# A change to a kernel

A Trainium2 kernel in raw Bass. Each change is traced through the code before it is run; then its result is given, and at the end why.

## The inputs

From the reference program:

~~~python
D_MODEL = 1024
BATCH = 1
SEQ = 1024
DEPTH = 1
DEC_BATCH = 8
DEC_SEQ = 16
PAST_LEN = 512
CHUNK = 64
Q_BLOCK = 128
EPS = 1e-6
M_HEAD_DIM = 64
M_INNER = D_MODEL
M_HEADS = M_INNER // M_HEAD_DIM
M_GROUPS = 4
M_HPG = M_HEADS // M_GROUPS
M_STATE = 128
CONV_W = 4
CONV_DIM = M_INNER + 2 * M_GROUPS * M_STATE
SB_HEAD_DIM = 64
SB_HEADS = D_MODEL // SB_HEAD_DIM
SB_WIDTH = SB_HEADS * SB_HEAD_DIM
SB_SCALE = SB_HEAD_DIM ** -0.5
D_FF = -(-8 * D_MODEL // (3 * 256)) * 256
PLE_DIM = 256
OFF_Z = 0
OFF_XBC = OFF_Z + M_INNER
OFF_DT = OFF_XBC + CONV_DIM
OFF_Q = OFF_DT + M_HEADS
OFF_K = OFF_Q + SB_WIDTH
OFF_V = OFF_K + SB_WIDTH
OFF_GA = OFF_V + SB_WIDTH
OFF_GB = OFF_GA + D_MODEL
IN_COLS = OFF_GB + D_MODEL
kernel_name = "ssd_stickbreaking_gated_hybrid_step"
~~~

The reference program's inputs, by name, type and shape:

~~~text
x_prompt: float32 [1, 1024, 1024]
x_sample: float32 [8, 16, 1024]
cache_k: float32 [1, 8, 16, 512, 64]
cache_v: float32 [1, 8, 16, 512, 64]
state_conv: float32 [1, 8, 3, 2048]
state_ssm: float32 [1, 8, 16, 64, 128]
p_prompt: float32 [1, 1, 1024, 256]
p_sample: float32 [1, 8, 16, 256]
norm_mix_g: float32 [1, 1024]
w_in: float32 [1, 1024, 8208]
conv_w: float32 [1, 4, 2048]
conv_b: float32 [1, 2048]
dt_bias: float32 [1, 16]
a_log: float32 [1, 16]
d_skip: float32 [1, 16]
mnorm_g: float32 [1, 1024]
w_a: float32 [1, 1024, 1024]
w_b: float32 [1, 1024, 1024]
w_out: float32 [1, 1024, 1024]
norm_ffn_g: float32 [1, 1024]
w_gate: float32 [1, 1024, 2816]
w_up: float32 [1, 1024, 2816]
w_down: float32 [1, 2816, 1024]
norm_ple_g: float32 [1, 1024]
w_ple_gate: float32 [1, 1024, 1024]
w_ple: float32 [1, 256, 1024]
final_norm_g: float32 [1024]
~~~

## The kernel

This version passes the check below. Parts that the changes do not touch are left out, as marked.

~~~python
import numpy as np
from collections import namedtuple
from contextlib import ExitStack
import concourse.bass as bass
from concourse import mybir
from concourse.alu_op_type import AluOpType as ALU
F32 = mybir.dt.float32
F32R = mybir.dt.float32r
BF16 = mybir.dt.bfloat16
ACT = mybir.ActivationFunctionType
ds = bass.ds
D, SEQ, NB, TD, PAST = 1024, 1024, 8, 16, 512
EPS = 1e-6
NEG = -1e30
P = 128
KT = D // P
ROWS = SEQ + NB * TD
RT = ROWS // P
RBN = 384
NRB = ROWS // RBN
PT = SEQ // P
HD, NH, NG, HPG, NS = 64, 16, 4, 4, 128
# ... lines 23 to 28 left out
OFF_DT = OFF_XBC + XBC
OFF_Q = OFF_DT + NH
# ... lines 31 to 36 left out
HEAD = 4
START, DMA_HEAD = 1, 16
V_MIX, V_CW, V_CB, V_MN, V_FFN, V_PLE, V_ALL = 0, 8, 72, 88, 96, 104, 112
# ... lines 40 to 57 left out
def turn_columns(u):
    kind, t, h, s0, n, first = UNITS[u][:6]
    end = SEQ
    if not first:
# ... lines 62 to 65 left out
class WeightStream:
    def __init__(self, S):
        self.S = S
    def load(self, sp, u0, per, i, src):
        S = self.S
        sp.wait_ge(S.lo_done, HEAD + u0 - 1 + i * per)
        dst = S.raw[u0 % 2][:, 0:src.shape[1] * src.shape[2]].rearrange("p (k c) -> p k c", k=src.shape[1])
        sp.dma_start(dst, src).then_inc(S.raw_in[u0 % 2], 16)
    def split_hi(self, act, u0, per, i, last_block, cols=D, home=None):
        S = self.S
        hi = S.w_hi[u0 % 2][:, 0:cols] if home is None else home[0]
        act.wait_ge(S.raw_in[u0 % 2], (u0 // 2 + 1) * 16 + i * (per // 2 * 16))
        if last_block is not None:
            act.wait_ge(S.acc_done, last_block)
        act.activation(hi, S.raw[u0 % 2][:, 0:cols], ACT.Copy).then_inc(S.hi_done, 1)
    def split_lo(self, dve, u0, per, i, last_block, cols=D, home=None):
        S = self.S
        hi, lo = (S.w_hi[u0 % 2][:, 0:cols], S.w_lo[u0 % 2][:, 0:cols]) if home is None else home
        dve.wait_ge(S.hi_done, HEAD + u0 + 1 + i * per)
        if last_block is not None:
            dve.wait_ge(S.acc_done, last_block)
        dve.tensor_tensor(lo, S.raw[u0 % 2][:, 0:cols], hi.bitcast(F32), ALU.subtract).then_inc(S.lo_done, 1)
def product_block(S, pe, slot, acc, rhs, rb, ready, free, kts=KT, more=None, before=None):
    if ready is not None:
        pe.wait_ge(S.lo_done, ready)
    pe.wait_ge(*free)
    hi = S.w_hi[slot][:, 0:kts * P].rearrange("p (k c) -> p k c", k=kts)
    lo = S.w_lo[slot][:, 0:kts * P].rearrange("p (k c) -> p k c", k=kts)
# ... lines 94 to 96 left out
    for k in range(kts):
        if before is not None:
            before(k)
        for w, a in ((hi, a_hi), (hi, a_lo), (lo, a_hi)):
            last = pe.matmul(acc[:, 0:RBN], w[:, k, :], a[:, k, rows],
                             start=(n == 0), stop=(n == 3 * kts - 1 and more is None))
            n += 1
# ... lines 104 to 109 stand in the diff
    dve.tensor_tensor(t, var, out, ALU.mult).then_inc(sem, 1)
    dve.wait_ge(sem, base + 2)
    dve.tensor_tensor(t, t, out, ALU.mult).then_inc(sem, 1)
    dve.wait_ge(sem, base + 3)
# ... lines 114 to 117 left out
def stage_prologue(nc, S, A, first_tiles):
    with ExitStack() as ctx:
        def sb(name, shape, dt=F32):
            return ctx.enter_context(nc.sbuf_tensor(name, shape, dt))
# ... lines 122 to 124 left out
        gain = sb("mix_gain", [P, D])
        vec_rows = sb("vec_rows", [V_ALL, P])
        mean_sq = sb("mean_sq", [P, RT])
# ... lines 128 to 137 stand in the diff
        groups = ((0, 2), (2, 5), (5, RT))
        with nc.Block() as block:
            @block.sync
            def _(sp):
                def rows_in(r):
                    src = A.x_prompt[0, r * P:(r + 1) * P, :] if r < PT else A.x_sample.rearrange("b t d -> (b t) d")
                    sp.dma_start(x_rows[r][:, :], src).then_inc(x_in[r], 16)
# ... lines 145 to 152 stand in the diff
                    n = v.shape[0] // P
                    sp.dma_start(vec_rows[at:at + n, :], v.rearrange("(k p) -> k p", p=P)).then_inc(vec_in, 16)
                sp.dma_start(vec_rows[V_CW:V_CB, :],
# ... lines 156 to 165 stand in the diff
                def link(ins):
                    count[0] += 1
                    ins.then_inc(made, 1)
# ... lines 169 to 174 left out
                fill(S.ident[:, :], 0.0)
                sel(S.ident[:, :], S.ident[:, :], ALU.not_equal, 1.0, 0, [[-1, P]], 1)
# ... lines 177 to 186 left out
                link(pool.tensor_copy(S.ident_b[:, :], S.ident[:, :]))
# ... lines 188 to 199 left out
            def _(act):
                act.nop().then_inc(S.hi_done, HEAD)
                act.nop().then_inc(S.acc_read_a, HEAD)
# ... lines 203 to 215 left out
                def high(r):
                    act.wait_ge(x_t, r + 1)
                    act.activation(S.R0_hi[:, :, r * P:(r + 1) * P], pt[r % 3][:, :, :], ACT.Copy).then_inc(hi_ev, 1)
# ... lines 219 to 224 left out
                for r, later in enumerate(((5,), (6, 7), (8,))):
                    high(r)
                    for m in later:
                        square(m)
# ... lines 229 to 235 stand in the diff
                for s in (S.lo_done, S.acc_read_v, S.tp_drained, S.p_done, S.dve_steps.sem):
                    dve.nop().then_inc(s, HEAD)
                dve.wait_ge(gain_in, 16)
# ... lines 239 to 246 left out
                def low(r):
                    dve.wait_ge(hi_ev, r + 1)
                    cols = slice(r * P, (r + 1) * P)
                    dve.tensor_tensor(S.R0_lo[:, :, cols], pt[r % 3][:, :, :],
                                      S.R0_hi[:, :, cols].bitcast(F32), ALU.subtract).then_inc(lo_ev, 1)
                for g, (r0, r1) in enumerate(groups):
                    factors(g)
                    for r in range(r0, r1):
                        dve.scalar_tensor_tensor(x_rows[r][:, :], x_rows[r][:, :], rstd[:, r:r + 1],
# ... lines 256 to 276 stand in the diff
                        pe.wait_ge(lo_ev, r - 2)
# ... lines 278 to 285 stand in the diff
    for t in range(PT):
        n = (t + 1) * P
        top = max(0, n - n % 512 if n % 512 else n - 512)
        out.append(("p", t, top, n - top, True, top == 0))
# ... lines 290 to 294 left out
DU = double_units()
ND = len(DU)
def units_of(d):
# ... lines 298 to 300 left out
    _, t, s0, n, first, final = DU[d]
    return [("p", t, h, s0, n, first, final) for h in range(2)]
UNITS = [u for d in range(ND) for u in units_of(d)]
# ... lines 304 to 310 left out
TURN_AT = {d + LAG + 1: j for j, d in enumerate(S_AT)}
# ... lines 312 to 332 left out
def block_slot(last, m):
    return next(n for n, at in enumerate(FILL[last]) if any(x[0] == m and x[2] == KT for x in at))
# ... lines 335 to 354 left out
        if last and s in DT_AT:
# ... lines 356 to 364 left out
TP_PAIRS = len(KV) + NTP * (NH // 2 - 1) + len(TP[True])
STAGE_OF = (1, 0, 1, 0, 1, 0, None, None, None, 0, 1, 0)
class Turn:
    def __init__(self, i, par, last=False):
        self.i, self.par, self.last = i, par, last
    def tp(self, ev):
        return HEAD + len(KV) + NTP * self.i + TP[self.last].index(ev) + 1
    def bank_free(self, ev):
# ... lines 373 to 379 stand in the diff
        def sb(name, shape, dt=F32):
            return ctx.enter_context(nc.sbuf_tensor(name, shape, dt))
        sem = S.sem
        q_hi, q_lo = sb("q_hi", [P, ROWS], F32R), sb("q_lo", [P, ROWS], F32R)
# ... lines 384 to 396 left out
        kc_t = sb("k_cache_t", [P, 4, PAST])
        o_t = sb("o_t", [P, ROWS])
        o_s = sb("o_sample", [P, P])
        gate = [sb(f"gate{n}", [P, RBN]) for n in range(2)]
        def bank(name):
            return ctx.enter_context(nc.psum_tensor(name, [P, 512], F32))
        acc = [bank("acc0"), bank("acc1")]
        zb = [bank("z0"), bank("z1")]
        tp = [bank("tp0"), bank("tp1"), bank("tp2")]
        ob = bank("o")
        kc_in, vc_in, o_stored = [sem(f"kc_in{n}") for n in range(4)], sem("vc_in"), sem("o_st")
        kv_stored = [sem(f"kv_st{n}") for n in range(2)]
        gate_stored = [sem(f"gt_st{n}") for n in range(3)]
        raw, mag, rate = [kv_out[0][:, :, :].rearrange("p r c -> p (r c)")[:, a:b]
                          for a, b in ((0, RT * NH), (RT * NH, 2 * RT * NH), (2 * RT * NH, 2 * RT * NH + NH))]
        by_head = [v.rearrange("p (r h) -> p r h", h=NH) for v in (raw, mag)]
# ... lines 413 to 435 left out
        def sync(sp):
# ... lines 437 to 462 left out
            def store_gate(t, rb):
                sp.wait_ge(S.acc_read_a, b_end(t.i, (3 if t.last else 6) + rb))
                sp.dma_start(S.d_gate_a[ds(t.i, 1), :, rb * RBN:(rb + 1) * RBN].rearrange("a p n -> (a p) n"),
                             gate[rb % 2][:, :]).then_inc(gate_stored[rb], 16)
            def weight(t, j):
                if t.last:
                    src = next_tiles[4 + j]
                elif isinstance(t.i, int):
                    src = next_tiles[j]
# ... lines 472 to 477 stand in the diff
                for m in range(3):
                    if j < 2:
                        store_rows(0, 3 * j + m, pre_tp(KV[3 * j + m]))
                S.W.load(sp, u0 + 4 + j, 4, 0, tiles(p, n))
# ... lines 482 to 504 left out
        def tensor(pe):
            def product(block, tile, m, k0, k1):
                a, slot, rb = acc[block % 2], (u0 + tile) % 2, m % 3
                hi, lo = [w[slot][:, :].rearrange("p (k c) -> p k c", k=KT) for w in (S.w_hi, S.w_lo)]
                rows = slice(rb * RBN, (rb + 1) * RBN)
                for k in range(k0, k1):
                    for n, (w, x) in enumerate(((hi, S.R0_hi), (hi, S.R0_lo), (lo, S.R0_hi))):
                        last = pe.matmul(a[:, 0:RBN], w[:, k, :], x[:, k, rows],
                                         start=(k == 0 and n == 0), stop=(k == KT - 1 and n == 2))
                if k1 == KT:
                    last.then_inc(S.acc_done, 1)
            def fill(t, slot):
                for m, k0, k1 in FILL[t.last][slot]:
                    if k0 == 0:
                        pe.wait_ge(S.lo_done, HEAD + u0 + PRE_TILES + 4 * t.i + m // 3 + 1)
                        pe.wait_ge(S.acc_read_a, b_end(t.i, m) - 2)
                    product(b0 + PRE_BLOCKS + m, PRE_TILES + m // 3, m, k0, k1)
            def turn_rows(ev, n, staged, free):
                pe.wait_ge(S.acc_read_a, staged)
# ... lines 524 to 527 left out
                for r in range(3):
                    last = pe.transpose(out[:, r * P:(r + 1) * P], src[:, r * P:(r + 1) * P], S.ident[:, :])
                last.then_inc(S.tp_done, 1)
            def rows_of(t, slot):
                for ev in ROWS_AT[t.last][slot]:
# ... lines 533 to 536 left out
            def cache_t(t, b):
                pe.wait_ge(kc_in[b % 4], 128 * t.i + 64 * (b // 4 + 1))
                out = open_tp(t, ("cache", b))
                for s in range(4):
                    last = pe.transpose(out[:, s * P:(s + 1) * P], kc[:, b % 4, s, :, :].rearrange("p h d -> p (h d)"), S.ident[:, :])
                last.then_inc(S.tp_done, 1)
            def scores(t, d):
                pe.wait_ge(S.gg_done, HEAD + NU * t.i + 2 * d)
                if DU[d][0] == "p":
                    _, r, s0, n, first, final = DU[d]
                    if first and r % 3 == 0:
                        pe.wait_ge(packed, 6 * t.i + 3 + r // 3 + 1)
                    cut = s0 + n > r * P
                    for m, (q, k) in enumerate(((q_hi, k_hi), (q_lo, k_hi), (q_hi, k_lo))):
# ... lines 551 to 573 left out
            def transposes(t, d):
                for u in (2 * d, 2 * d + 1):
# ... lines 576 to 579 left out
                    for c in range(n // P):
                        src = w[:, c:PAST:4] if kind == "old" else w[:, c * P:(c + 1) * P]
                        last = pe.transpose(out[:, c * P:(c + 1) * P], src, S.ident[:, :])
                    last.then_inc(S.tp_done, 1)
            def values(t, d):
# ... lines 585 to 588 left out
                if DU[d][0] == "p":
                    _, r, s0, n, first, final = DU[d]
                    if first:
                        pe.wait_ge(S.o_read, HEAD + NO * t.i + o_bank(d))
                    for c in range(n // P):
                        for h, w in enumerate((w0, w1)):
                            last = pe.matmul(o[64 * h:64 * h + 64, 0:P],
                                             v_rows[t.par][:, s0 // P + c, 64 * h:64 * h + 64], w[:, c, :],
                                             start=(first and c == 0), stop=(final and c == n // P - 1))
# ... lines 598 to 608 left out
            def turn_o(t, j):
                pe.wait_ge(S.o_read, HEAD + NO * t.i + O_BANKS.index(("s", j)) + 1)
                out = open_tp(t, ("o", j))
                pe.transpose(out[:, 0:P], o_s[:, :], S.ident[:, :]).then_inc(S.tp_done, 1)
            def dt_rows(t):
                pe.wait_ge(S.acc_read_a, b_end(t.i, 2))
                out = open_tp(t, ("dt", 0))
                for r in range(RT):
                    last = pe.transpose(out[:, 32 * r:32 * r + 32], S.dt_t[0:32, r * P:(r + 1) * P], S.ident[0:32, 0:32])
                last.then_inc(S.tp_done, 1)
            def dt_totals(t):
                pe.wait_ge(dt_dve, 4)
                out = open_tp(t, ("dt", 1))
                n, n0 = PT * NH, RT * NH
# ... lines 623 to 628 left out
                                     S.same_batch[:, 0:P:TD], start=True, stop=True)
                last.then_inc(S.tp_done, 1)
            def pre_rows(m):
# ... lines 632 to 640 stand in the diff
                for s in range(STEPS):
                    if s < ND:
                        scores(t, s)
# ... lines 644 to 657 left out
        def scalar(act):
            def evict_qk(src, buf, kind, rb, par):
# ... lines 660 to 669 left out
                act.activation(buf[:, :], src, ACT.Copy).then_inc(S.acc_read_a, 1)
            def pre_block(m):
                act.wait_ge(S.acc_done, pre_end(m))
                src, buf = acc[(b0 + m) % 2][:, 0:RBN], stage[m % 2]
# ... lines 674 to 678 left out
                if m // 3 == 1:
                    act.activation(buf[:, :], src, ACT.Copy).then_inc(S.acc_read_a, 1)
                else:
                    evict_qk(src, buf, "q" if m >= 6 else "k", m % 3, 0)
            def copy_block(t, m):
                act.wait_ge(S.acc_done, b_end(t.i, m))
                src = acc[(b0 + PRE_BLOCKS + m) % 2][:, 0:RBN]
                kind, rb, n = "kvgq"[m // 3], m % 3, 6 * (t.i + 1)
                if kind == "g":
# ... lines 688 to 693 left out
                    act.activation(gate[rb % 2][:, :], src, ACT.Sigmoid).then_inc(S.acc_read_a, 1)
# ... lines 695 to 705 left out
                if kind == "v":
                    act.activation(buf[:, :], src, ACT.Copy).then_inc(S.acc_read_a, 1)
                else:
                    evict_qk(src, buf, kind, rb, 1 - t.par)
            def last_block(t, m):
# ... lines 711 to 713 left out
                act.wait_ge(S.acc_done, b_end(t.i, m))
                rb = m % 3
                act.activation(S.dt_t[:, rb * RBN:(rb + 1) * RBN], acc[(b0 + PRE_BLOCKS + m) % 2][:, 0:RBN], ACT.Copy)\
                   .then_inc(S.acc_read_a, 1)
            def copy_block_gate(t, rb):
                act.wait_ge(S.acc_done, b_end(t.i, 3 + rb))
# ... lines 720 to 725 left out
                act.activation(gate[rb % 2][:, :], acc[(b0 + PRE_BLOCKS + 3 + rb) % 2][:, 0:RBN], ACT.Sigmoid)\
                   .then_inc(S.acc_read_a, 1)
# ... lines 728 to 786 left out
        def vector(dve):
            def low(buf, kind, rb, par, staged):
                cols = slice(rb * RBN, (rb + 1) * RBN)
                dve.wait_ge(S.acc_read_a, staged)
                hi, lo = (q_hi, q_lo) if kind == "q" else (k_hi[par], k_lo[par])
                dve.tensor_tensor(lo[:, cols], buf[:, :], hi[:, cols].bitcast(F32), ALU.subtract).then_inc(packed, 1)
# ... lines 793 to 830 left out
            def over_tiles(v):
                return v.unsqueeze(1).to_broadcast([P, RT, NH])
            def logits(t):
                dve.wait_ge(S.tp_done, t.tp(("dt", 0)))
                for n, per in enumerate((KV0, KV1)):
                    dve.wait_ge(kv_stored[n], DMA_HEAD + N * per)
                src = tp[TP[t.last].index(("dt", 0)) % 3]
                dve.tensor_tensor(by_head[0], src[:, 0:32 * RT].rearrange("p (r c) -> p r c", c=32)[:, :, 0:NH],
# ... lines 839 to 841 left out
            def step_sizes():
# ... lines 843 to 849 left out
                dve.tensor_copy(S.dt_t[:, 0:D].rearrange("p (h d) -> p h d", h=NH),
                                S.dta[:, PT, :].unsqueeze(2).to_broadcast([P, NH, HD])).then_inc(dt_dve, 1)
            def totals(t):
                n = RT * NH
# ... lines 854 to 864 left out
            def scan(t, u):
                n, first = UNITS[u][4:6]
# ... lines 867 to 869 left out
                if first:
# ... lines 871 to 873 left out
                lf = left[left_of(u)]
                k = keep[u % 2]
                dve.tensor_tensor_scan(rev(lf, c0, c1), rev(k, 0, n), rev(k, 0, n),
                                       lf[:, c1:c1 + 1], ALU.mult, ALU.bypass).then_inc(S.p_done, 1)
# ... lines 878 to 883 stand in the diff
                if 1 <= m <= 6:
                    drain_rows(0, 0, KV[m - 1], tp[(m - 1) % 2], pre_tp(KV[m - 1]))
                if m % 3 == 2:
                    S.W.split_lo(dve, u0 + 2 + m // 3, 4, 0, pre_end(m))
            for t in turns(dve.Fori):
                for s in range(STEPS):
# ... lines 890 to 908 left out
                    for m in BLOCKS_AT[t.last][s]:
                        if not t.last and m // 3 in (0, 3):
                            low(stage[STAGE_OF[m]], "kvgq"[m // 3], m % 3, 1 - t.par, b_end(t.i, m))
                        if m % 3 == 2:
                            S.W.split_lo(dve, u0 + PRE_TILES + 2 + m // 3, 4, t.i, b_end(t.i, m))
# ... lines 914 to 934 left out
def stage_ssd(nc, S, A, b0, ba0, u0, t0, tiles, next_tiles):
    BPI, PER = 24, 8
    HC = HPG * HD
    with ExitStack() as ctx:
        def sb(name, shape, dt=F32):
            return ctx.enter_context(nc.sbuf_tensor(name, shape, dt))
        def bank(name):
            return ctx.enter_context(nc.psum_tensor(name, [P, 512], F32))
# ... lines 943 to 969 left out
        acc = [bank("sacc1"), bank("sacc0")][::-1]
# ... lines 971 to 982 left out
        S.y_stored = y_st
# ... lines 984 to 1055 left out
        def tensor(pe):
# ... lines 1057 to 1059 left out
            def product(i, n):
                product_block(S, pe, (u0 + n // 3) % 2, acc[n % 2], rhs, n % 3,
                              HEAD + u0 + PER * i + n // 3 + 1,
                              (S.acc_read_a, HEAD + ba0 + BPI * i + n - 1))
# ... lines 1064 to 1187 left out
        def scalar(act):
# ... lines 1189 to 1191 left out
            def copy_block(i, n):
                act.wait_ge(S.acc_done, b_end(i, n))
# ... lines 1194 to 1214 left out
                ins.then_inc(S.acc_read_a, 1)
# ... lines 1216 to 1223 left out
            def z_sig(i, q):
                act.wait_ge(silu_done, START + 4 * i + 4)
                act.wait_ge(silu_z, START + 2 * i + q)
                act.wait_ge(S.acc_read_a, a_end(i, 14 + 3 * q))
                act.activation(sg[:, :], zt[:, q, :], ACT.Sigmoid).then_inc(sg_done, 1)
            def gb_sig(i, q):
                act.wait_ge(S.acc_read_a, a_end(i, 20 + 3 * q))
# ... lines 1231 to 1277 left out
        def vector(dve):
# ... lines 1279 to 1299 left out
            def conv(i, m):
                q = SSD_ORDER[m]
                dve.wait_ge(S.acc_read_a, a_end(i, 3 * m + 2))
# ... lines 1303 to 1400 left out
            dve.wait_ge(S.acc_done, b_end(0, 0))
# ... lines 1402 to 1471 left out
def tools(nc, S, ctx, tag):
    def sb(name, shape, dt=F32):
        return ctx.enter_context(nc.sbuf_tensor(f"{tag}_{name}", shape, dt))
    def bank(name):
        return ctx.enter_context(nc.psum_tensor(f"{tag}_{name}", [P, 512], F32))
    def sem(name):
        return S.sem(f"{tag}_{name}")
    return sb, bank, sem
# ... lines 1480 to 1495 left out
def stage_attention_out(nc, S, A, ctx, b0, bv0, u0, tiles, next_tiles):
    sb, bank, sem = tools(nc, S, ctx, "a")
# ... lines 1498 to 1501 left out
    acc = S.bank[0:6]
# ... lines 1503 to 1505 left out
    hi_done, lo_done = sem("hi"), sem("lo")
    S.part_stored, S.y_split = stored, lo_done
    def sync(sp):
        for s in stored:
            sp.nop().then_inc(s, DMA_HEAD)
        def source(src, m, j):
            sp.wait_ge(lo_done, m - 1)
# ... lines 1513 to 1515 left out
        for m in range(KT):
            if m >= 4:
                sp.wait_ge(lo_done, m - 3)
# ... lines 1519 to 1532 left out
    def tensor(pe):
        for j in range(2):
            pe.wait_ge(S.lo_done, HEAD + u0 + j + 1)
        parts = [[w[(u0 + j) % 2][:, :].rearrange("p (k c) -> p k c", k=KT) for w in (S.w_hi, S.w_lo)]
                 for j in range(2)]
        for k in range(KT):
            pe.wait_ge(lo_done, k + 1)
            for n in range(6):
                hi, lo = parts[n // 3]
# ... lines 1542 to 1544 left out
                if k == KT - 1:
                    last.then_inc(S.acc_done, 1)
# ... lines 1547 to 1550 left out
    def scalar(act):
# ... lines 1552 to 1554 left out
        with act.Fori(0, KT // 2) as i:
            for j in range(2):
                act.wait_ge(src_in[j], 16 * (KT // 4 + 1) + 16 * i)
                act.activation(flat_tile(S.R0_hi, 2 * i + j), src_t[j][:, :], ACT.Copy).then_inc(hi_done, 1)
                S.W.split_hi(act, u0 + j + 2, 2, i, HEAD + b0 + 6 * i + 3 * j + 3)
    def vector(dve):
        for m in range(KT):
# ... lines 1562 to 1564 left out
            dve.tensor_tensor(S.R1_lo[:, m, :], first_src[m % 4][:, :], S.R1_hi[:, m, :].bitcast(F32),
                              ALU.subtract).then_inc(lo_done, 1)
        with dve.Fori(0, KT // 2) as i:
            for n in range(6):
# ... lines 1569 to 1572 left out
                dve.wait_ge(S.acc_done, HEAD + b0 + 6 * i + n + 1)
                dve.tensor_tensor(out[j][:, rb_cols(n % 3)], acc[n][:, 0:RBN], gate[j][:, rb_cols(n % 3)],
                                  ALU.mult).then_inc(S.acc_read_v, 1)
                if n % 3 == 1:
                    dve.wait_ge(hi_done, 2 * i + KT + j + 1)
                    dve.tensor_tensor(flat_tile(S.R0_lo, 2 * i + j), src_t[j][:, :],
                                      flat_tile(S.R0_hi, 2 * i + j).bitcast(F32), ALU.subtract)\
                       .then_inc(lo_done, 1)
# ... lines 1581 to 1583 left out
def stage_merge(nc, S, A, ctx, b0, bv0, u0, tiles, next_tiles):
    sb, bank, sem = tools(nc, S, ctx, "b")
# ... lines 1586 to 1588 left out
    acc = S.bank[0:6]
    gate_in = [sem("gate_in0"), sem("gate_in1")]
    hi_done, sum_done, lo_done = sem("hi"), sem("sum"), sem("lo")
    S.merged = lo_done
    def sync(sp):
# ... lines 1594 to 1596 left out
        def work(i, j, last):
            if not last:
                sp.wait_ge(lo_done, 6 * i + 3 * j + 3)
# ... lines 1600 to 1621 left out
    def vector(dve):
        def low(i, n):
# ... lines 1624 to 1626 left out
            dve.tensor_tensor(S.R1_lo[:, d, cols].rearrange("p a n -> p (a n)"), part[j][:, cols],
                              S.R1_hi[:, d, cols].rearrange("p a n -> p (a n)").bitcast(F32),
                              ALU.subtract).then_inc(lo_done, 1)
        with dve.Fori(0, KT // 2) as i:
            for n in range(6):
# ... lines 1632 to 1634 left out
                dve.wait_ge(S.acc_done, HEAD + b0 + 6 * i + n + 1)
# ... lines 1636 to 1644 left out
def stage_out(nc, S, A, ctx, b0, bv0, u0, tiles, next_tiles):
    sb, bank, sem = tools(nc, S, ctx, "c")
# ... lines 1647 to 1650 left out
    acc = S.bank[0:6]
    x_in, stored = [sem("x_in0"), sem("x_in1")], [sem("st0"), sem("st1")]
    S.x_stored = stored
# ... lines 1654 to 1656 left out
    S.first_x = first_x
# ... lines 1658 to 1663 left out
    hi_done, lo_done, sq_done, ss_done, col_done, zeroed = (
        sem("hi"), sem("lo"), sem("sq"), sem("ss"), sem("col"), sem("zeroed"))
    S.hf_split, S.x_squares = lo_done, ss_done
# ... lines 1667 to 1678 left out
        def block(i, n, before=None):
# ... lines 1680 to 1712 left out
    def vector(dve):
        dve.nop().then_inc(lo_done, START)
        dve.memset(S.ss[:, :], 0.0).then_inc(zeroed, 1)
        with dve.Fori(0, KT // 2) as i:
            dve.wait_ge(hi_done, START + 6 * i)
            dve.wait_ge(lo_done, START + 6 * i)
            dve.tensor_copy(gcol[:, :], S.vec[:, ds(V_FFN + 2 * i, 2)]).then_inc(col_done, 1)
            dve.wait_ge(col_done, i + 1)
            for n in range(6):
# ... lines 1722 to 1725 left out
                dve.wait_ge(S.acc_done, HEAD + b0 + 6 * i + n + 1)
                dve.tensor_copy(xs[j][:, cols], acc[n][:, 0:RBN]).then_inc(S.acc_read_v, 1)
                dve.wait_ge(hi_done, START + 6 * i + n + 1)
                d = ds(2 * i + j, 1)
                dve.scalar_tensor_tensor(S.R0_lo[:, d, cols].rearrange("p a n -> p (a n)"), xs[j][:, cols],
                                         gcol[:, j:j + 1],
                                         S.R0_hi[:, d, cols].rearrange("p a n -> p (a n)").bitcast(F32),
                                         ALU.mult, ALU.subtract).then_inc(lo_done, 1)
# ... lines 1734 to 1749 left out
def stage_ffn(nc, S, A, ctx, own, b0, bv0, u0, next_tiles):
    N = FT // 2
    sb, bank, sem = tools(nc, S, ctx, "f")
# ... lines 1753 to 1758 left out
    sb, bank, sem = tools(nc, S, own, "f")
    first_emb = [sb(f"first_emb_{n}", [P, 2 * P], F32R)[:, :] for n in ("hi", "lo")]
# ... lines 1761 to 1763 left out
    first_gate_w = [sb(f"first_gate_{n}", [P, D], F32R)[:, :] for n in ("hi", "lo")]
    squares = gs + sg
    acc, sums = S.bank[0:6], S.bank[6:8]
    x_in = sem("x_in")
    p_in, pt_done, phi_done, plo_done = sem("p_in"), sem("pt"), sem("phi"), sem("plo")
    sum_done, var_done, root_done = sem("sum"), sem("var"), sem("root")
    sg_done, hi_done, sq_done, xg_done = sem("sg"), sem("hi"), sem("sq"), sem("xg")
# ... lines 1771 to 1773 left out
    S.f = Store()
    S.f.rstd, S.f.gs, S.f.sg, S.f.p_hi, S.f.p_lo = rstd, gs, sg, p_hi, p_lo
    S.f.first_gate, S.f.first_emb = first_gate_w, first_emb
    S.f.plo_done, S.f.ss_done, S.f.xg_done = plo_done, ss_done, xg_done
# ... lines 1778 to 1783 left out
    def slot(part, n):
# ... lines 1785 to 1788 left out
    def sync(sp):
        for s in S.x_stored:
            sp.wait_ge(s, DMA_HEAD + 16 * KT // 2)
        sp.wait_ge(S.acc_done, HEAD + b0)
# ... lines 1793 to 1804 left out
    def tensor(pe, first_gate, first_emb_block):
        def up(i, part, n, before=None):
# ... lines 1807 to 1812 left out
        def down(i):
            for n in range(24):
# ... lines 1815 to 1818 left out
                pe.wait_ge(S.lo_done, HEAD + u0 + 4 + 6 * (i - 1) + (0 if final else 2) + half + 1)
# ... lines 1820 to 1832 left out
                last.then_inc(S.acc_done, 1)
# ... lines 1834 to 1883 left out
    def scalar(act):
# ... lines 1885 to 1890 left out
        def highs(i, k):
            for rb in range(3):
                act.wait_ge(hid_done, 6 * i + 3 * k + rb + 1)
                if k == 0 and rb == 0 and not (isinstance(i, int) and i == 0):
                    act.wait_ge(S.acc_done, HEAD + b0 + blk(i, "down", 24))
                act.activation(act_hi[:, k, rb_cols(rb)], hid[k][:, rb_cols(rb)], ACT.Copy).then_inc(hi_done, 1)
        split(u0 + 2, 2, 0, HEAD + b0 + 3)
        for rb in range(NRB):
# ... lines 1899 to 1925 left out
        for d in range(KT):
            for rb in range(3):
# ... lines 1928 to 1931 left out
                act.activation(S.R0_hi[:, d, rb_cols(rb)], x[:, d, rb_cols(rb)], ACT.Copy,
                               scale=S.vec[:, V_PLE + d:V_PLE + d + 1]).then_inc(hi_done, 1)
# ... lines 1934 to 1942 left out
    def vector(dve):
        def gate_up(i, part, k):
            for rb in range(3):
                n = blk(i, part, rb)
                dve.wait_ge(S.acc_done, HEAD + b0 + n + 1)
# ... lines 1948 to 1951 left out
            for rb in range(3):
# ... lines 1953 to 1955 left out
                dve.wait_ge(S.acc_done, HEAD + b0 + n + 1)
# ... lines 1957 to 1976 left out
        def down(i, final=False):
            b = HEAD + b0 + 12 + 36 * (i - 1) + (0 if final else 6)
            for n in range(24):
                d, rb = n // 3, n % 3
                dve.wait_ge(S.acc_done, b + n + 1)
# ... lines 1982 to 2009 left out
        for rb in range(NRB):
# ... lines 2011 to 2013 left out
        for rb in range(NRB):
# ... lines 2015 to 2056 left out
def stage_end(nc, S, A, ctx, b0, bv0, u0):
    sb, bank, sem = tools(nc, S, ctx, "p")
# ... lines 2059 to 2062 left out
    last_gate = [sb(f"last_gate_{n}", [P, D], F32R)[:, :] for n in ("hi", "lo")]
    last_emb = [sb(f"last_emb_{n}", [P, 2 * P], F32R)[:, :] for n in ("hi", "lo")]
# ... lines 2065 to 2081 left out
    def product(pe, a, hi, lo, rhs, rb, kts, k0=0, k1=None):
        k1 = kts if k1 is None else k1
        wh, wl = [w[:, 0:kts * P].rearrange("p (k c) -> p k c", k=kts) for w in (hi, lo)]
        for k in range(k0, k1):
            for m, (w, r) in enumerate(((wh, rhs[0]), (wh, rhs[1]), (wl, rhs[0]))):
                last = pe.matmul(a[:, 0:RBN], w[:, k, :], r[:, k, rb_cols(rb)],
                                 start=(k == 0 and m == 0), stop=(k == kts - 1 and m == 2))
        if k1 == kts:
            last.then_inc(S.acc_done, 1)
    def first_gate(pe, k, banks, free):
        for rb in range(NRB):
            if k == 0:
                pe.wait_ge(S.lo_done, HEAD + u0 + 1)
# ... lines 2095 to 2097 left out
    def first_emb_block(pe, rb):
        if rb == 0:
            pe.wait_ge(plo_done, 6)
            pe.wait_ge(S.lo_done, HEAD + u0 + 2)
        pe.wait_ge(S.acc_read_v, HEAD + bv0 - 2 + rb)
        product(pe, embs[rb], *f.first_emb, (p_hi, p_lo), rb, 2)
    def sync(sp):
        sp.wait_ge(S.acc_done, HEAD + b0)
# ... lines 2106 to 2115 left out
    def tensor(pe):
        for rb in range(NRB):
# ... lines 2118 to 2122 left out
        def emb_block(i, rb, free):
            pe.wait_ge(S.lo_done, HEAD + u0 + 2 * i + 2)
# ... lines 2125 to 2127 left out
        with pe.Fori(1, ND2) as i:
            for rb in range(NRB):
                pe.wait_ge(S.lo_done, HEAD + u0 + 2 * i + 1)
# ... lines 2131 to 2134 left out
        def turn(r, k0=0, k1=KT):
# ... lines 2136 to 2147 left out
        for rb in range(NRB):
            for e in range(4):
                hi, lo, u = last_weights(e)
                pe.wait_ge(S.lo_done, HEAD + u + 1)
# ... lines 2152 to 2163 left out
        for rb in range(NRB):
# ... lines 2165 to 2188 left out
        for rb in range(NRB):
# ... lines 2190 to 2202 left out
    def vector(dve):
        dve.nop().then_inc(mul_done, START)
        for rb in range(NRB):
# ... lines 2206 to 2208 left out
        def scaled(m, a, g, rb, done=None):
            dve.wait_ge(S.acc_done, HEAD + b0 + (m + 1 if done is None else done))
            dve.tensor_tensor(g[:, :], a[:, 0:RBN], rstd[:, rb_cols(rb)], ALU.mult).then_inc(S.acc_read_v, 1)
        def added(m, a, g, e, sig, xv):
            dve.wait_ge(S.acc_done, HEAD + b0 + m + 1)
# ... lines 2214 to 2221 left out
        for rb in range(NRB):
# ... lines 2223 to 2255 left out
        for rb in range(NRB):
            m, rows = 6 * ND2 + 4 * rb, range(3 * rb - 3, 3 * rb) if rb else ()
            dve.wait_ge(mul_done, START + 3 * ND2 + 2 * rb)
            scaled(m, S.bank[0], gs[0], rb)
            added(m + 1, S.bank[1], gs[0], emb[0], 3 * ND2 + 2 * rb + 1, x[:, ND2, rb_cols(rb)])
# ... lines 2261 to 2264 left out
            scaled(m + 2, S.bank[0], gs[1], rb)
            for r in rows[1:2]:
                row_out(r)
            added(m + 3, S.bank[1], gs[1], emb[1], 3 * ND2 + 2 * rb + 2, x[:, ND2 + 1, rb_cols(rb)])
# ... lines 2269 to 2280 left out
def hybrid_step(nc, A):
    S = Store()
    with ExitStack() as ctx:
        def sb(name, shape, dt=F32):
            return ctx.enter_context(nc.sbuf_tensor(name, shape, dt))
        def sem(name):
            return ctx.enter_context(nc.semaphore(name))
        S.sem = sem
        S.W = WeightStream(S)
        def dram(name):
            return nc.dram_tensor(name, (KT, P, ROWS), F32).ap()
        S.d_gate_a, S.d_gate_b, S.d_o, S.d_y, S.d_part, S.d_x = [
            dram(n) for n in ("s_gate_a", "s_gate_b", "s_o", "s_y", "s_attention_part", "s_x")]
        S.acc_done, S.acc_read_a, S.acc_read_v = sem("acc_done"), sem("acc_read_a"), sem("acc_read_v")
        S.hi_done, S.lo_done, S.raw_in = sem("w_hi_done"), sem("w_lo_done"), [sem("raw_in0"), sem("raw_in1")]
        S.z_done, S.tp_done, S.av_done = sem("z_done"), sem("tp_done"), sem("av_done")
        S.kk_done, S.gg_done, S.o_read = sem("keep_done"), sem("grab_done"), sem("o_read")
        S.tp_drained, S.p_done, S.pw_done = sem("tp_drained"), sem("left_done"), sem("weights_done")
        S.dve_steps = Steps(sem("dve_steps"))
        S.raw = [sb(f"w_raw{n}", [P, D]) for n in range(2)]
        S.w_hi = [sb(f"w_hi{n}", [P, D], F32R) for n in range(2)]
        S.w_lo = [sb(f"w_lo{n}", [P, D], F32R) for n in range(2)]
        S.R0_hi, S.R0_lo = sb("operand0_hi", [P, KT, ROWS], F32R), sb("operand0_lo", [P, KT, ROWS], F32R)
        S.ident, S.ones = sb("ident", [P, P]), sb("ones", [P, P])
        S.ident_b, S.mask_p = sb("ident_bf16", [P, P], BF16), sb("mask_prompt", [P, P], BF16)
        S.mask_s = [sb(f"mask_sample{n}", [P, P], BF16) for n in range(2)]
        S.tri, S.tri_s, S.same_batch = sb("tri", [P, P]), sb("tri_sample", [P, P]), sb("same_batch", [P, P])
        S.vec = sb("vectors", [P, V_ALL])
        S.dt_bias, S.a_log, S.d_heads, S.d_chan = sb("dt_bias", [P, NH]), sb("a_log", [P, NH]), sb("d_heads", [P, NH]), sb("d_chan", [P, KT])
        S.heads = sb("head_values", [P, 5, RT, NH])
        S.dt, S.dta, S.dsum, S.dt_end, S.chunk_decay = [S.heads[:, n, :, :] for n in range(5)]
        S.batch_decay = sb("batch_decay", [P, KT, NB])
        w_in, w_a, w_b, w_out = A.w_in[0], A.w_a[0], A.w_b[0], A.w_out[0]
        def pair_tiles(i, j):
            return wsrc(w_in, (OFF_K, OFF_V, OFF_GA, OFF_Q)[j] + i * P)
# ... lines 2316 to 2320 left out
            return lambda i, j: wsrc(w, (2 * i + j) * P)
        a_t, b_t, c_t = by_two(w_a), by_two(w_b), by_two(w_out)
        first = [pair_tiles(0, 0), pair_tiles(0, 1), pair_tiles(0, 3), pair_tiles(1, 0)]
        ssd_first = [ssd_tiles(0, j) for j in range(4)]
        up_first = [wsrc(w, f * P) for f in range(2) for w in (A.w_gate[0], A.w_up[0])]
        def four(t):
            return [t(0, 0), t(0, 1), t(1, 0), t(1, 1)]
        with ExitStack() as tmp:
            S.tmp = tmp.enter_context(nc.sbuf_tensor("mask_tmp", [P, P], F32))
            stage_prologue(nc, S, A, first)
        dt_tile = wsrc(w_in, OFF_DT)
        u = b = ba = bv = 0
# ... lines 2333 to 2339 stand in the diff
        edges = ExitStack()
        S.stream = edges.enter_context(nc.sbuf_tensor("stream", [P, 4, XP_COLS], F32))
        ssd = stage_ssd(nc, S, A, b, ba, u, t0, ssd_tiles, four(b_t))
        with nc.Block() as block:
            @block.sync
            def _(sp):
                pairs_part.sync(sp)
                ssd.sync(sp)
            @block.tensor
            def _(pe):
                pairs_part.tensor(pe)
                ssd.tensor(pe)
            @block.scalar
            def _(act):
                pairs_part.scalar(act)
                ssd.scalar(act)
            @block.vector
            def _(dve):
                pairs_part.vector(dve)
                ssd.vector(dve)
            @block.gpsimd
            def _(pool):
                pairs_part.gpsimd(pool)
                ssd.gpsimd(pool)
        u, b = u + 8 * NG, b + 8 * NRB * NG
        with ExitStack() as banks, ExitStack() as late:
            with ExitStack() as end:
                S.pair = [end.enter_context(nc.psum_tensor(f"banks{n}", [P, 1024], F32)) for n in range(4)]
            S.bank = [banks.enter_context(nc.psum_tensor(f"bank{n}", [P, 512], F32)) for n in range(8)]
            tiles, blocks = KT, KT * NRB
            with ExitStack() as two:
                S.R1_hi = two.enter_context(nc.sbuf_tensor("operand1_hi", [P, KT, ROWS], F32R))
                S.R1_lo = two.enter_context(nc.sbuf_tensor("operand1_lo", [P, KT, ROWS], F32R))
                S.spare = two.enter_context(nc.sbuf_tensor("spare", [P, 2, ROWS], F32))
                attention = stage_attention_out(nc, S, A, two, b, bv, u, b_t, four(a_t))
                merge = stage_merge(nc, S, A, two, b + blocks, bv + blocks, u + tiles, a_t, four(c_t))
                out = stage_out(nc, S, A, two, b + 2 * blocks, bv + 2 * blocks, u + 2 * tiles, c_t, up_first)
            u, b, bv = u + 3 * tiles, b + 3 * blocks, bv + 3 * blocks
            edges.close()
            S.p_hi = late.enter_context(nc.sbuf_tensor("p_hi", [P, 2, ROWS], F32R))
            S.p_lo = late.enter_context(nc.sbuf_tensor("p_lo", [P, 2, ROWS], F32R))
            S.x_t = late.enter_context(nc.sbuf_tensor("x_t", [P, KT, ROWS], F32))
            with ExitStack() as own:
# ... lines 2383 to 2422 left out
_OUTS = [((1, SEQ, D), "y_prompt"), ((NB, TD, D), "y_sample"),
         ((1, 1, NH, SEQ, HD), "new_k_prompt"), ((1, 1, NH, SEQ, HD), "new_v_prompt"),
         ((1, 1, 3, XBC), "new_conv_prompt"), ((1, 1, NH, HD, NS), "new_ssm_prompt"),
# ... lines 2426 to 2433 left out
    arrays, A = {}, Store()
# ... lines 2435 to 2437 left out
        A.__dict__[name] = nc.dram_tensor(f"in_{name}", a.shape, _mybir.dt.from_np(a.dtype), kind="ExternalInput").ap()
    for shape, name in _OUTS:
        A.__dict__[name] = nc.dram_tensor(f"out_{name}", shape, _mybir.dt.float32, kind="ExternalOutput").ap()
# ... lines 2441 to 2443 left out
~~~

## The check

Each version is built for the chip and then run in the instruction-level simulator with its race detector on. The run must end, and the outputs must be finite and agree with the reference within bounds. A version can fail by a data race, a semaphore race, a deadlock, NaN or inf, wrong values, a read of memory that it has not written, or a refusal by the build. The simulator fills memory that was never written with NaN and refuses most reads of bytes that still belong to an earlier tile.

## Change 1, to the kernel above

~~~diff
--- before.py
+++ after.py
@@ -104,6 +104,14 @@
     if more is not None:
         last = more()
     last.then_inc(S.acc_done, 1)
+def first_product(S, pe, acc, slot, rb, k0, k1):
+    hi, lo = [w[slot][:, :].rearrange("p (k c) -> p k c", k=KT) for w in (S.w_hi, S.w_lo)]
+    for k in range(k0, k1):
+        for n, (w, x) in enumerate(((hi, S.R0_hi), (hi, S.R0_lo), (lo, S.R0_hi))):
+            last = pe.matmul(acc[:, 0:RBN], w[:, k, :], x[:, k, rb * RBN:(rb + 1) * RBN],
+                             start=(k == 0 and n == 0), stop=(k == KT - 1 and n == 2))
+    if k1 == KT:
+        last.then_inc(S.acc_done, 1)
 def inverse_root(dve, var, root, t, out, sem, base):
     dve.reciprocal(out, root).then_inc(sem, 1)
     dve.wait_ge(sem, base + 1)
@@ -128,10 +136,11 @@
         var, root, newton, rstd = [sb(f"mix_{n}", [P, RT]) for n in ("var", "root", "newton", "rstd")]
         mask_f = sb("mask_f", [P, 64])
         mask_g = sb("mask_g", [P, 64])
+        acc = [ctx.enter_context(nc.psum_tensor(f"first_acc{n}", [P, 512], F32)) for n in range(2)]
         pt = [ctx.enter_context(nc.psum_tensor(f"x_t{n}", [P, KT, P], F32)) for n in range(3)]
-        pv = ctx.enter_context(nc.psum_tensor("vec_t", [P, V_ALL], F32))
         vec_in, par_in, gain_in = sem("vec_in"), sem("par_in"), sem("gain_in")
         x_in = [sem(f"x_in{n}") for n in range(RT)]
+        S.par_in = par_in
         made, sq_done, root_done, h_done = sem("made"), sem("sq_done"), sem("root_done"), sem("h_rows_done")
         x_t, vec_t, hi_ev, lo_ev = sem("x_tdone"), sem("vec_tdone"), sem("h_hi_done"), sem("h_lo_done")
         var_done, newton_done = sem("mix_var_done"), sem("newton_done")
@@ -145,8 +154,12 @@
                 for r in range(2):
                     rows_in(r)
                 sp.dma_start(gain[:, :], A.norm_mix_g[0:1, :].to_broadcast([P, D])).then_inc(gain_in, 16)
-                for r in range(2, RT):
+                for r in range(2, 5):
                     rows_in(r)
+                S.W.load(sp, 0, 2, 0, first_tiles[0])
+                for r in range(5, RT):
+                    rows_in(r)
+                S.W.load(sp, 1, 2, 0, first_tiles[1])
                 table = [(A.norm_mix_g[0], V_MIX), (A.conv_b[0], V_CB), (A.mnorm_g[0], V_MN),
                          (A.norm_ffn_g[0], V_FFN), (A.norm_ple_g[0], V_PLE)]
                 for v, at in table:
@@ -156,10 +169,7 @@
                              A.conv_w[0].rearrange("t (c p) -> (t c) p", p=P)).then_inc(vec_in, 16)
                 for v, dst in ((A.dt_bias, S.dt_bias), (A.a_log, S.a_log), (A.d_skip, S.d_heads)):
                     sp.dma_start(dst[:, :], v[0:1, :].to_broadcast([P, NH])).then_inc(par_in, 16)
-                S.W.load(sp, 0, 2, 0, first_tiles[0])
-                S.W.load(sp, 1, 2, 0, first_tiles[1])
                 S.W.load(sp, 2, 2, 0, first_tiles[2])
-                S.W.load(sp, 3, 2, 0, first_tiles[3])
             @block.gpsimd
             def _(pool):
                 count = [0]
@@ -229,7 +239,8 @@
                 roots(2)
                 for r in range(3, RT):
                     high(r)
-                S.W.split_hi(act, 0, 2, 0, HEAD)
+                    if r == 3:
+                        S.W.split_hi(act, 0, 2, 0, HEAD)
                 S.W.split_hi(act, 1, 2, 0, HEAD)
             @block.vector
             def _(dve):
@@ -256,21 +267,21 @@
                                                  gain[:, :], ALU.mult, ALU.mult).then_inc(h_done, 1)
                         if r >= 2:
                             low(r - 2)
+                        if r == 5:
+                            S.W.split_lo(dve, 0, 2, 0, HEAD)
                 low(RT - 2)
                 low(RT - 1)
-                S.W.split_lo(dve, 0, 2, 0, HEAD)
-                S.W.split_lo(dve, 1, 2, 0, HEAD)
                 dve.wait_ge(vec_t, 1)
-                dve.tensor_copy(S.vec[:, :], pv[:, :])
-                dve.wait_ge(par_in, 48)
-                for h in range(2):
-                    dve.tensor_copy(S.d_chan[64 * h:64 * h + 64, :],
-                                    S.d_heads[64 * h:64 * h + 64, :].rearrange("p (k h) -> p k h", h=2)[:, :, h])
+                dve.tensor_copy(S.vec[:, :], pt[0][:, 0, 0:V_ALL])
             @block.tensor
             def _(pe):
                 for s in (S.acc_done, S.z_done, S.tp_done, S.av_done):
                     pe.nop().then_inc(s, HEAD)
                 pe.wait_ge(made, 2)
+                def first_block(m, k0, k1):
+                    pe.wait_ge(lo_ev, 3 * m + 3)
+                    pe.wait_ge(S.lo_done, HEAD + 1)
+                    first_product(S, pe, acc[m], 0, m, k0, k1)
                 for r in range(RT):
                     pe.wait_ge(h_done, r + 1)
                     if r >= 3:
@@ -278,8 +289,13 @@
                     for k in range(KT):
                         last = pe.transpose(pt[r % 3][:, k, :], x_rows[r][:, k * P:(k + 1) * P], S.ident[:, :])
                     last.then_inc(x_t, 1)
+                    if r >= 6:
+                        first_block(0, 3 * (r - 6), min(3 * (r - 5), KT))
+                first_block(1, 0, 4)
                 pe.wait_ge(vec_in, 6 * 16)
-                pe.transpose(pv[:, :], vec_rows[:, :], S.ident[0:V_ALL, 0:V_ALL]).then_inc(vec_t, 1)
+                pe.wait_ge(lo_ev, RT - 2)
+                pe.transpose(pt[0][:, 0, 0:V_ALL], vec_rows[:, :], S.ident[0:V_ALL, 0:V_ALL]).then_inc(vec_t, 1)
+                first_block(1, 4, KT)
 Engines = namedtuple("Engines", "sync tensor scalar vector gpsimd")
 def double_units():
     out = []
@@ -373,7 +389,7 @@
         return self.tp(ev) - (3 if TP[self.last].index(ev) >= 2 else 2)
     def unit(self, u):
         return HEAD + NU * self.i + u + 1
-def stage_pairs(nc, S, A, b0, u0, tiles, next_tiles):
+def stage_pairs(nc, S, A, b0, u0, tiles, next_tiles, fourth_tile):
     N = NH // 2
     assert NTP % 3 == 2 and NO % 2 == 0 and NU % 4 == 0 and N % 2 == 0, (NTP, NO, NU)
     with ExitStack() as ctx:
@@ -472,6 +488,7 @@
                 else:
                     src = tiles(t.i + (1 if j == 2 else 2), j)
                 S.W.load(sp, u0 + PRE_TILES + 4 + j, 4, t.i, src)
+            S.W.load(sp, u0 + 3, 2, 0, fourth_tile)
             for b in range(4):
                 cache_k(0, b)
             for j, (p, n) in enumerate(((1, 1), (0, 2), (1, 3))):
@@ -632,9 +649,10 @@
                 ev = KV[m]
                 turn_rows(ev, None, pre_end(m), HEAD + m - 1)
             for m in range(PRE_BLOCKS):
-                pe.wait_ge(S.lo_done, HEAD + u0 + m // 3 + 1)
-                pe.wait_ge(S.acc_read_a, HEAD + b0 + m - 1)
-                product(b0 + m, m // 3, m, 0, KT)
+                if m >= 2:
+                    pe.wait_ge(S.lo_done, HEAD + u0 + m // 3 + 1)
+                    pe.wait_ge(S.acc_read_a, HEAD + b0 + m - 1)
+                    product(b0 + m, m // 3, m, 0, KT)
                 if 1 <= m <= 6:
                     pre_rows(m - 1)
             for t in turns(pe.Fori):
@@ -878,6 +896,11 @@
             dve.memset(q_diag[:, :, :, :], 0.0).then_inc(zeroed, 1)
             for n in range(2):
                 dve.memset(left[n][:, SEQ:SEQ + 1], 1.0)
+            S.W.split_lo(dve, u0 + 1, 2, 0, HEAD)
+            dve.wait_ge(S.par_in, 48)
+            for h in range(2):
+                dve.tensor_copy(S.d_chan[64 * h:64 * h + 64, :],
+                                S.d_heads[64 * h:64 * h + 64, :].rearrange("p (k h) -> p k h", h=2)[:, :, h])
             for m in range(PRE_BLOCKS):
                 if m // 3 != 1:
                     low(stage[m % 2], "q" if m >= 6 else "k", m % 3, 0, pre_end(m))
@@ -2333,7 +2356,7 @@
         with ExitStack() as pairs:
             S.v_rows = [pairs.enter_context(nc.sbuf_tensor(f"v_rows{n}", [P, RT, P], F32)) for n in range(2)]
             S.dt_t = S.v_rows[0][:, :, :].rearrange("p r c -> p (r c)")
-            pairs_part = stage_pairs(nc, S, A, b, u, pair_tiles, [dt_tile, pair_tiles(NH // 2 - 1, 2)] + ssd_first)
+            pairs_part = stage_pairs(nc, S, A, b, u, pair_tiles, [dt_tile, pair_tiles(NH // 2 - 1, 2)] + ssd_first, first[3])
             u, b, ba, t0 = 4 * NH // 2 + 1, (4 * NH // 2 + 1) * NRB, (4 * NH // 2 + 1) * NRB, TP_PAIRS
         S.o_in = [sem(f"o_in{n}") for n in range(4)]
         S.ss = ctx.enter_context(nc.sbuf_tensor("sq_sums", [P, ROWS], F32))
~~~

### Trace

1. The hunks, in order.
- `first_product`: new matmul helper over `S.w_hi/w_lo[slot]`, `S.R0_hi/R0_lo` and `acc`; increments `S.acc_done` when `k1 == KT`.
- Prologue allocation: adds PSUM `first_acc0/1` before `pt`, drops `pv`, exports `S.par_in`.
- Sync: load 0 moves among the row loads and load 1 right behind them; load 3 leaves.
- Scalar: `split_hi(0)` moves behind `high(3)`.
- Vector: `split_lo(0)` moves to r == 5; `split_lo(1)` and the `d_chan` copies leave; `S.vec` is read from `pt[0]`.
- Tensor: `first_block` calls, a wait on `lo_ev`, the vector transpose into `pt[0]`.
- `stage_pairs`: new argument; sync gains load `u0 + 3`; tensor skips products m = 0, 1; vector gains `split_lo(u0 + 1)` and the `d_chan` copies.
- Call site passes `first[3]`.

2. PSUM space. A `pt` tile is 8 × 128 × 4 = 4096 bytes, two banks; three take six. Each `first_acc` is 2048 bytes. The total is 16384 bytes, all 8 banks, which fits now that `pv` is gone. In allocation order `first_acc0/1` take banks 0 and 1, and `acc0/acc1` are the first PSUM allocations of `stage_pairs`, so they fall on the same addresses. The transpose output `pt[0][:, 0, 0:112]` is 448 bytes of fp32 within one bank, legal for TensorE.

3. Weight loads. `load` waits `lo_done >= HEAD + u0 - 1`: 3, 4, 5, 6 for loads 0 to 3. VectorE's opening nop gives 4, so loads 0 and 1 issue at once into `raw[0]` and `raw[1]`. Load 2 needs 5, given by `split_lo(0)`, the last prologue reader of `raw[0]`. Load 3 needs 6, now given by `split_lo(1)` in the pairs vector stream, which waits `hi_done >= 6`, reached in the prologue. Load 3 moved with it, so the prologue cannot stall on it. `raw_in[0]` has load 2 gated behind the wait for 16, so that count is unambiguous.

4. Deadlock in the prologue? `split_hi(0)` waits `raw_in[0] >= 16` and `acc_done >= 4` (PE's nop), after `high(3)`, which needs `x_t >= 4`. Transpose 3 needs `h_done >= 4` and `lo_ev >= 1`; VectorE issues `low(0)` at r = 2. At r = 5 VectorE runs `low(3)` (`hi_ev >= 4`), then `split_lo(0)` (`hi_done >= 5`); both arrive in ScalarE's order. On PE at r = 6: `h_done >= 7`, `lo_ev >= 4`, then `first_block(0, 0, 3)` needs `lo_ev >= 3` and `lo_done >= 5`, already produced. r = 7 runs k 3..6, r = 8 runs k 6..8 and makes `acc_done` 5. `first_block(1, 0, 4)` needs `lo_ev >= 6`; `low(5)` runs at r = 7. No cycle forms.

5. Operands of the products. Block 0 reads `R0` columns 0..384 (tiles 0 to 2), covered by `lo_ev >= 3`; each `low(r)` follows `hi_ev >= r + 1`, so the hi parts are covered too. Block 1 reads 384..768, tiles 3 to 5, under `lo_ev >= 6`. Weights of slot 0 are covered by `lo_done >= 5`. The transposes between parts of a group write banks 2 to 7; the Trainium skill, PSUM — Partial Sum Buffer, limits the bit clearing to the bank that holds the output, so the open groups in banks 0 and 1 keep accumulating.

6. The vector transpose into `pt[0]`. The last tile there is r = 6, read by `high(6)` and `low(6)`. `low(6)` is the seventh increment, and `pe.wait_ge(lo_ev, RT - 2)` waits for 7. VectorE reads the result after `vec_t >= 1`; ScalarE meanwhile reads only `pt[1]` and `pt[2]`. This reuse is ordered.

7. Counts in `stage_pairs`. Two prologue increments put `acc_done` at 6, the value products 0 and 1 used to give. Product m = 2 waits `lo_done >= 5` and `acc_read_a >= 5`, so bank 0 is drained before reuse. m = 3 waits `lo_done >= 6`, the moved `split_lo(1)`. Its wait `acc_done >= HEAD` is long met. `w_hi[0]` is overwritten after `pre_end(2)`, behind all three slot-0 products. The `d_chan` copies keep `par_in >= 48`, three DMAs of 16. The early increments to 5 and 6 cannot disturb the prologue's `acc_done >= 4` waits, since block 0 follows `split_lo(0)`; `split_hi(1)`'s wait for 4 comes after the same engine's earlier wait for 4.

8. Who writes the bytes that `pre_block` reads, under that name? `pre_block(0)` takes `src = acc[(b0 + m) % 2][:, 0:RBN]`, and in `stage_pairs` `acc = [bank("acc0"), bank("acc1")]`. Before the change `product(b0 + m, ...)` wrote `acc0` for m = 0 and `acc1` for m = 1. The guard `if m >= 2:` removes both. The results now go to `first_acc0/1`, entered on the prologue's `ExitStack` and released when `stage_prologue` returns. No handle passes over: the call site adds only `first[3]`. The first write to `acc0` is product m = 2, which waits `acc_read_a >= 5`, that is, for the read in `pre_block(0)` itself. So ScalarE's first eviction reads `acc0` before anything has written `acc0`. The addresses coincide (step 2) and the data there is right, but those bytes were last written as `first_acc0`, an earlier tile, and the check states that the simulator refuses most such reads. `evict_qk`'s body is left out, but it receives `src` and its printed line reads it. `pre_block(1)` meets the same case on `acc1`. Had the addresses differed, the read would hit another released tile or unwritten bytes, the same class.

9. Is that read at least ordered? `act.wait_ge(S.acc_done, pre_end(m))` follows the last matmul of block 0, which carries the increment, so no data race is involved; `pre_end` is left out.

10. Weighing. Space fits exactly, the prologue waits close without a cycle, and the `pt[0]` reuse is closed by `pe.wait_ge(lo_ev, RT - 2)`. The one fault that holds on every schedule is step 8: the first ScalarE read in `stage_pairs` takes `acc0` while its bytes still belong to `first_acc0`. The forecast is that the run stops there, at `pre_block(0)`, on a read of another tile's data.

Verdict before the run: it reads memory that it has not written, or goes out of bounds (chance of passing: 22 in 100).

### Result

The version read memory that it had not written, or went out of bounds.

~~~text
RuntimeError: Attempt to read data for psum tensor acc0 (id: 6) accessed memory that's potentially conflicting with
  - first_acc0 (line 139, 
~~~

## Trying a fix

Step 8 found it: the message's `acc0` (id 6) is what `pre_block(0)` reads, and `first_acc0` (line 139; text cut after it) owns the bytes. Both stages need one pair of handles. `hybrid_step` should own the pair; `par_in` is allocated there too.

~~~diff
--- before.py
+++ after.py
@@ -137,9 +137,8 @@
         mask_f = sb("mask_f", [P, 64])
         mask_g = sb("mask_g", [P, 64])
-        acc = [ctx.enter_context(nc.psum_tensor(f"first_acc{n}", [P, 512], F32)) for n in range(2)]
+        acc = S.first_acc
         pt = [ctx.enter_context(nc.psum_tensor(f"x_t{n}", [P, KT, P], F32)) for n in range(3)]
-        vec_in, par_in, gain_in = sem("vec_in"), sem("par_in"), sem("gain_in")
+        vec_in, par_in, gain_in = sem("vec_in"), S.par_in, sem("gain_in")
         x_in = [sem(f"x_in{n}") for n in range(RT)]
-        S.par_in = par_in
         made, sq_done, root_done, h_done = sem("made"), sem("sq_done"), sem("root_done"), sem("h_rows_done")
         x_t, vec_t, hi_ev, lo_ev = sem("x_tdone"), sem("vec_tdone"), sem("h_hi_done"), sem("h_lo_done")
@@ -417,5 +416,5 @@
         def bank(name):
             return ctx.enter_context(nc.psum_tensor(name, [P, 512], F32))
-        acc = [bank("acc0"), bank("acc1")]
+        acc = S.first_acc
         zb = [bank("z0"), bank("z1")]
         tp = [bank("tp0"), bank("tp1"), bank("tp2")]
@@ -2349,4 +2348,7 @@
         def four(t):
             return [t(0, 0), t(0, 1), t(1, 0), t(1, 1)]
+        S.par_in = sem("par_in")
+        accs = ExitStack()
+        S.first_acc = [accs.enter_context(nc.psum_tensor(f"acc{n}", [P, 512], F32)) for n in range(2)]
         with ExitStack() as tmp:
             S.tmp = tmp.enter_context(nc.sbuf_tensor("mask_tmp", [P, P], F32))
@@ -2359,4 +2361,5 @@
             pairs_part = stage_pairs(nc, S, A, b, u, pair_tiles, [dt_tile, pair_tiles(NH // 2 - 1, 2)] + ssd_first, first[3])
             u, b, ba, t0 = 4 * NH // 2 + 1, (4 * NH // 2 + 1) * NRB, (4 * NH // 2 + 1) * NRB, TP_PAIRS
+        accs.close()
         S.o_in = [sem(f"o_in{n}") for n in range(4)]
         S.ss = ctx.enter_context(nc.sbuf_tensor("sq_sums", [P, ROWS], F32))
~~~

The matmuls in the prologue and the reads in `pre_block` now name the same two live tensors. Two banks plus six fill PSUM in either stage, and `accs.close()` frees the pair before `stage_ssd` allocates. `par_in` also outlives the prologue. The counts are unchanged. The remaining risk is a fault hidden behind the first, in the left-out lines or in the work moved across the stage boundary, so a pass is likely but not certain. Chance of passing: 84 in 100.

The patched version passed the check.

The run confirms that one live pair of handles ends the refused read and that no further fault shows; the patched version was not run on a chip. The patch gives both stages one live pair of tiles, as the check asks, and no longer leans on two allocations falling on the same addresses. Where they did fall on the same addresses, the matmuls and reads on `acc0` and `acc1` do the same before and after it, so for them the patch only quiets the check. It gives up no overlap. That `pre_block(0)` is the reader is inferred. The `par_in` part is a guess at the left-out definition of `sem` in the prologue.

## Why change 1 failed

The deciding rule is the check's: most reads of bytes that still belong to an earlier tile are refused. Before the change, products 0 and 1 wrote the very tensors that the evictions read, in one stage.

On a chip (not run) the overlap and the wait on `S.acc_done` would likely deliver the right sums, since the Trainium skill, PSUM — Partial Sum Buffer, has data stay in PSUM until overwritten; only the checker objects.

The trace in hindsight. Step 8 decided it. Step 2 took bank placement from allocation order, which no printed line states; the message confirms the overlap for `acc0`, and the start of the run confirms that the 16384 bytes fit. Step 8 rested on the left-out body of `evict_qk` and step 9 on the left-out `pre_end`, both flagged there; the message does not name the reading instruction. The patched version keeps the loads, splits, `lo_ev` waits and the `pt[0]` reuse unchanged, so its pass speaks for steps 3 to 6 and for the counts in step 7 in the simulator; of the semaphores, it changes only where `par_in` is allocated. The `acc1` case of step 8 was not reached in the failing run.

To carry over. When a producer moves into an earlier stage and its consumer stays behind, check that both use the same tensor handle and that the allocation outlives the stage boundary; two same-shaped tensors that land on one address are still different tiles to this checker.
